# A change to a kernel

A Trainium2 kernel in raw Bass. Each change is traced through the code before it is run; then its result is given, and at the end why.

## The inputs

From the reference program:

~~~python
D_MODEL = 1024
BATCH = 1
SEQ = 256
DEPTH = 2
CHUNK = 64
Q_BLOCK = 128
EPS = 1e-6
POOL_WIDTH = D_MODEL // 4
POOL_WINDOWS = (2, 4, 8, 16)
POOL_GROUPS = len(POOL_WINDOWS)
POOL_GROUP_DIM = POOL_WIDTH // POOL_GROUPS
FOX_HEAD_DIM = 64
FOX_WIDTH = D_MODEL - POOL_WIDTH
FOX_HEADS = FOX_WIDTH // FOX_HEAD_DIM
SB_WIDTH = D_MODEL // 2
SB_HEAD_DIM = 64
SB_HEADS = SB_WIDTH // SB_HEAD_DIM
MLSTM_WIDTH = D_MODEL - SB_WIDTH
MLSTM_HEADS = 4
MLSTM_HEAD_DIM = MLSTM_WIDTH // MLSTM_HEADS
CONV_WIDTH = 4
D_FF = 7 * D_MODEL // 2
N_EXPERTS = 8
TOP_K = 2
EXPERT_ROWS = 128
EVEN_IN = POOL_WIDTH + 3 * FOX_WIDTH + FOX_HEADS
ODD_IN = 3 * SB_WIDTH + 4 * MLSTM_WIDTH + 2 * MLSTM_HEADS
kernel_name = 'hybrid_pool_fox_stickbreak_mlstm_moe_trunk'
F32 = jnp.float32
_drawn_inputs = setup_inputs
def setup_inputs(seed: int = 0) -> dict:
    key = jax.random.key(seed)
    ks = jax.random.split(key, 24)
    n_even = (DEPTH + 1) // 2
    n_odd = DEPTH // 2
    def dense(k, shape, fan_in):
        return jax.random.normal(k, shape, F32) * fan_in ** -0.5
    def gain(k, shape):
        return 1.0 + 0.1 * jax.random.normal(k, shape, F32)
    return {
        'x': jax.random.normal(ks[0], (BATCH, SEQ, D_MODEL), F32),
        'norm_mix_g': gain(ks[1], (DEPTH, D_MODEL)),
        'norm_ffn_g': gain(ks[2], (DEPTH, D_MODEL)),
        'norm_final_g': gain(ks[3], (D_MODEL,)),
        'ev_w_in': dense(ks[4], (n_even, D_MODEL, EVEN_IN), D_MODEL),
        'ev_b_forget': jax.random.uniform(ks[5], (n_even, FOX_HEADS), F32, 1.0, 6.0),
        'ev_pool_w': dense(ks[6], (n_even, POOL_GROUPS, POOL_GROUP_DIM, POOL_GROUP_DIM), POOL_GROUP_DIM),
        'ev_pool_scale': gain(ks[7], (n_even, POOL_WIDTH)),
        'ev_w_out': dense(ks[8], (n_even, D_MODEL, D_MODEL), D_MODEL),
        'ffn_w_gate': dense(ks[9], (n_even, D_MODEL, D_FF), D_MODEL),
        'ffn_w_up': dense(ks[10], (n_even, D_MODEL, D_FF), D_MODEL),
        'ffn_w_down': dense(ks[11], (n_even, D_FF, D_MODEL), D_FF),
        'od_w_in': dense(ks[12], (n_odd, D_MODEL, ODD_IN), D_MODEL),
        'od_b_igate': 0.1 * jax.random.normal(ks[13], (n_odd, MLSTM_HEADS), F32),
        'od_b_fgate': jax.random.uniform(ks[14], (n_odd, MLSTM_HEADS), F32, 3.0, 6.0),
        'od_conv_w': dense(ks[15], (n_odd, CONV_WIDTH, 2 * MLSTM_WIDTH), CONV_WIDTH),
        'od_head_norm_g': gain(ks[16], (n_odd, MLSTM_HEADS, MLSTM_HEAD_DIM)),
        'od_w_out': dense(ks[17], (n_odd, D_MODEL, D_MODEL), D_MODEL),
        'moe_w_router': dense(ks[18], (n_odd, D_MODEL, N_EXPERTS), D_MODEL),
        'moe_w_gate': dense(ks[19], (n_odd, N_EXPERTS, D_MODEL, D_FF), D_MODEL),
        'moe_w_up': dense(ks[20], (n_odd, N_EXPERTS, D_MODEL, D_FF), D_MODEL),
        'moe_w_down': dense(ks[21], (n_odd, N_EXPERTS, D_FF, D_MODEL), D_FF),
    }
def setup_inputs(seed=0):
    import zlib
    import numpy as np
    out = dict(_drawn_inputs(seed))
    spreads = {}
    factors = {'od_b_igate': 200.0}
    for name, (base, spread) in spreads.items():
        noise = np.random.default_rng([zlib.crc32(name.encode()), seed]).standard_normal(out[name].shape)
        drawn = base * np.exp(spread * noise) if base else spread * noise
        out[name] = __import__('jax').numpy.asarray(drawn.astype(out[name].dtype))
    for name, factor in factors.items():
        out[name] = (out[name] * factor).astype(out[name].dtype)
    return out
~~~

## The kernel

This version passes the check below. Parts that the changes do not touch are left out, as marked.

~~~python
from contextlib import ExitStack
import numpy as np
import concourse.bass as bass
from concourse import mybir
F32 = mybir.dt.float32
F32R = mybir.dt.float32r
I32 = mybir.dt.int32
ALU = mybir.AluOpType
ACT = mybir.ActivationFunctionType
AX = mybir.AxisListType.X
P = 128
SEQ = 256
T = SEQ // P
DM = 1024
DK = DM // P
# ... lines 16 to 18 left out
HD = 64
# ... lines 20 to 22 left out
TAPS = 4
D_FF = 7 * DM // 2
FC = 512
NCH = D_FF // FC
NE = 8
GRP = 32
NG = 3
SLOTS = NG * GRP
NQ = P // GRP
NOVER = (2 * SEQ) // (SLOTS + 1)
NITEM = NE + NOVER
# ... lines 34 to 36 left out
SPLITS = 3
# ... lines 38 to 43 left out
N_FFN = N_WO0 + WO_PIECES
# ... lines 45 to 48 left out
PARTS = ((0, 2048), (2048, 1536))
WIDTHS = tuple(width // NQ for _, width in PARTS)
DPAIRS = tuple(width // (2 * P) for _, width in PARTS)
RING = 14 * PIECE
FULLS = 23
MASKED = -1e30
ARENA = 12288
S_COLS = 720
C_ID = 0
# ... lines 58 to 62 left out
C_IOTA = 896
# ... lines 64 to 66 left out
C_BAND = C_SLOTNO + 16
# ... lines 68 to 76 left out
def constants():
# ... lines 78 to 91 left out
    for g, w in enumerate(POOL_WINDOWS):
        band = np.where((ti <= to) & (ti > to - w), 1.0 / np.minimum(to + 1, w), 0.0) - (ti == to)
        for b, blk in enumerate((band[:P, :P], band[:P, P:], band[P:, P:])):
            at = C_BAND + (3 * g + b) * P
# ... lines 96 to 101 left out
        self.uses = {}
    def fill(self, name, bank, signals=1):
        self.count[bank] += 1
        self.signals[bank] += signals
        self.uses[name] = (bank, self.count[bank], self.signals[bank])
# ... lines 107 to 111 left out
EVEN_JOBS = [EVEN_COLUMNS[c] for c in (1, 4, 7, 2, 5, 8, 3, 6, 9, 0)]
ODD_JOBS = [ODD_COLUMNS[c] for c in (0, 2, 4, 1, 3, 5) + tuple(range(6, ODD_PIECES))]
# ... lines 114 to 124 left out
FFN_ORDER = []
# ... lines 126 to 130 left out
def ends_a_fill(key):
    kind, c, h = key
# ... lines 133 to 136 left out
EXPERT_ORDER = [(kind, part, k) for part in range(len(PARTS)) for kind in "gu" for k in range(DK)]
EXPERT_ORDER += [("d", part, m) for part in range(len(PARTS)) for m in range(DPAIRS[part])]
EXPERT_PIECES = len(EXPERT_ORDER)
assert EXPERT_PIECES == 2 * FULLS
def piece_size(key):
    kind, part, _ = key
# ... lines 143 to 149 stand in the diff
        if at == RING:
            at, turn = 0, turn + 1
        assert at + piece_size(key) <= RING
        places.append((turn, at))
# ... lines 154 to 156 left out
PLACES = ring_places()
TURNS = PLACES[-1][0] + 1
FIRST_TURN = sum(turn == 0 for turn, _ in PLACES)
def held_before(j):
    turn, at = PLACES[j]
    before = (turn - 1) % TURNS
# ... lines 163 to 170 stand in the diff
        for i in range(4):
            banks.fill(("norm", j, i), i)
    banks.fill("vectors", 7)
# ... lines 174 to 230 left out
    for h in range(ML_H):
        banks.fill(("ml_t", h), h % 2)
    norm(3)
# ... lines 234 to 256 stand in the diff
    uses, bank_fills_per_item, bank_signals_per_item = plan_banks()
    with ExitStack() as ctx:
        def sb(name, shape, dt=F32):
            return ctx.enter_context(nc.sbuf_tensor(name, shape, dt))
        def sem(name):
            return ctx.enter_context(nc.semaphore(name))
        bank = [ctx.enter_context(nc.psum_tensor(f"bank{b}", [P, 512], F32)) for b in range(8)]
        s_filled = [sem(f"filled{b}") for b in range(8)]
        s_drained = [sem(f"drained{b}") for b in range(8)]
# ... lines 266 to 271 left out
        expert_used = [sem(f"expert_used{q}") for q in range(NQ)]
        def ps(use):
            return bank[uses[use][0]][:, :]
        def filled(use, item=0):
            b, _, n = uses[use]
            return s_filled[b], n + item * bank_signals_per_item[b]
        def drained(use, item=0):
            b, n, _ = uses[use]
            return s_drained[b], n + item * bank_fills_per_item[b]
        def fill_sem(use):
            return s_filled[uses[use][0]]
        def drain_sem(use):
            return s_drained[uses[use][0]]
        def open_bank(pe, use, item=0):
            b, n, _ = uses[use]
            if n > 1:
                pe.wait_ge(s_drained[b], n - 1 + item * bank_fills_per_item[b])
# ... lines 289 to 293 left out
        mix_h_at = nc.sbuf_base - DK * SEQ * 4
        mix_l = sb("mix_l", [P, DK, SEQ], F32R)
        assert nc.sbuf_base == ring_at + RING * 4
        ring = nc.alloc_sbuf_tensor_at("ring", [P, RING], F32, offset=ring_at)
# ... lines 298 to 303 stand in the diff
        vec_rows = sb("vec_rows", [V_ALL, P])
        vec = sb("vec", [P, V_ALL])
        few_rows = sb("few_rows", [16, SEQ])
        w_small = sb("w_small", [P, DK, S_ALL])
# ... lines 308 to 315 left out
        s_cols = sb("s_cols", [P, S_COLS])
        arena = sb("arena", [P, ARENA])
# ... lines 318 to 323 stand in the diff
            size = int(np.prod(shape))
            v = region[:, at:at + size]
# ... lines 326 to 330 left out
        def layout(region, *parts):
            at, out = 0, []
            for shape in parts:
                out.append(view(region, at, *shape))
                at += int(np.prod(shape))
            taken[0] = max(taken[0], at)
            return out
# ... lines 338 to 340 left out
        _, f_silu, f_v = layout(arena, (16, SEQ), (2, SEQ), (2, SEQ))
        sq, sk, sv, mk_in, mqk, mv, sb_l, sb_sp, sb_w, ml_r, ml_f = layout(
            arena, (4, SEQ), (4, SEQ), (T, 512), (4, SEQ), (8, SEQ), (T * ML_H, 129), (2, 384), (3, 384), (4, 384),
            (ML_H, SEQ), (2, SEQ))
        assert taken[0] <= ARENA
        ml_e = sb_sp
# ... lines 347 to 356 stand in the diff
            s_cols, (T, FOX_H), (T, FOX_H), (T, FOX_H), (T, FOX_H), (T, FOX_H), (FOX_H, T), (FOX_H, T), (FOX_H, T),
            (T, 2 * ML_H), (T, ML_H), (T, ML_H), (T, ML_H), (T, ML_H), (T, ML_H), (ML_H, T), (ML_H, T), (ML_H, T),
            (ML_H, T), (ML_H, T))
        (r_log, r_cmp, r_eq, r_rank, r_sel, r_max, r_e, r_sum, r_gate, r_pos, r_cnt, r_over, r_more, r_oc, r_pick,
# ... lines 361 to 365 left out
        ident = cst[:, C_ID:C_ID + P]
# ... lines 367 to 381 left out
        ht_high = sem("ht_high")
        mix_high = sem("mix_high")
# ... lines 384 to 389 stand in the diff
        hn_ready = sem("hn_ready")
        dve_step = sem("dve_step")
# ... lines 392 to 423 left out
        sel_ready = sem("sel_ready")
# ... lines 425 to 434 left out
        def used(n):
# ... lines 436 to 444 left out
            key = FFN_ORDER[n - N_FFN]
            fill = ends_a_fill(key)
            if fill is not None:
                return filled(fill)
            return ffn_piece_used, FFN_COUNTED.index(key) + 1
        def split_done(n):
# ... lines 451 to 463 stand in the diff
                    eng.wait_ge(expert_used[q], pieces)
        def make_high(act, n):
# ... lines 466 to 468 left out
            nc.scalar.activation(high[:, n % SPLITS, :], raw[:, raw_slot(n), :], ACT.Copy).then_inc(high_ready, 1)
        def make_low(dve, n):
            dve.wait_ge(high_ready, n + 1)
            nc.vector.tensor_tensor(low[:, n % SPLITS, :], raw[:, raw_slot(n), :], high[:, n % SPLITS, :].bitcast(F32),
                                    ALU.subtract).then_inc(split_ready, 1)
        class Steps:
            def __init__(self, eng, s):
                self.eng, self.s, self.n = eng, s, 0
            def mark(self, ins):
                self.n += 1
                ins.then_inc(self.s, 1)
                return self.n
            def wait(self, n):
                self.eng.wait_ge(self.s, n)
            def done(self, ins):
                self.wait(self.mark(ins))
        def job_target(job):
            _, what, idx = job
            def pairs(b):
                return b[:, :].rearrange("p (c n) -> p c n", c=2)
            cols = slice(idx * SEQ, (idx + 1) * SEQ)
# ... lines 490 to 500 left out
            dst = {"q": fq, "k": fk, "sq": sq, "sk": sk, "mq": mq_in, "mk": mk_in}[what]
# ... lines 502 to 505 left out
        def _(sp):
# ... lines 507 to 522 left out
            def expert_piece(wt, j):
                kind, part, k = EXPERT_ORDER[j]
                dst = ring[:, PLACES[j][1]:PLACES[j][1] + piece_size(EXPERT_ORDER[j])]
                if kind == "d":
                    first = PARTS[part][0] // P + 2 * k
                    return dst.rearrange("p (k f) -> p k f", k=2), columns(wt, 0, first, first + 2, DM)
                return dst.rearrange("p (k f) -> p k f", k=1), columns(wt, PARTS[part][0], k, k + 1, PARTS[part][1])
            def load_expert(wt, j):
                dst, src = expert_piece(wt[EXPERT_ORDER[j][0]], j)
# ... lines 532 to 573 left out
            n_items = sp.value_load(route_i[0:1, 0:1], min_val=NE, max_val=NITEM)
# ... lines 575 to 584 left out
        def _(pe):
# ... lines 586 to 776 left out
            for j, key in enumerate(FFN_ORDER):
                kind, c, h = key
# ... lines 779 to 872 left out
            for h in range(ML_H):
# ... lines 874 to 878 left out
                last.then_inc(fill_sem(use), 1)
# ... lines 880 to 887 left out
            open_bank(pe, "rank")
            rk = ps("rank")
            mm(rk[:, 0:NE], u_inc, r_sel[:, 0, :], start=True, stop=True)
            mm(rk[:, NE:2 * NE], ones, r_sel[:, 0, :], start=True, stop=False)
# ... lines 892 to 997 stand in the diff
            steps = Steps(act, act_step)
            def high_parts(first, count=1):
                for n in range(first, first + count):
                    make_high(act, n)
            def mix_high_part(chunk, use, scale=1.0):
                act.wait_ge(*filled(use))
                fn(mix_h[:, chunk, :], ps(use)[:, 0:SEQ], ACT.Copy, scale=scale).then_inc(mix_high, 1)
            def squares(j, added=None):
                for t in range(T):
                    for n in (2 * t, 2 * t + 1) if added else ():
                        act.wait_ge(*drained(added + (n,)))
                    fn(hn[:, t, :], x[:, t, :], ACT.Square, accum_out=ssq[:, j, t:t + 1]).then_inc(ssq_ready, 1)
                act.wait_ge(inv_ready, j + 1)
                fn(rstd[:, j, :], inv_ms[:, j, :], ACT.Sqrt).then_inc(rstd_ready, 1)
            def norm_banks(j):
                for i in range(4):
                    act.wait_ge(*filled(("norm", j, i)))
                    fn(ht_h[:, 2 * i:2 * i + 2, :], ps(("norm", j, i)).rearrange("p (k c) -> p k c", k=2),
                       ACT.Copy).then_inc(ht_high, 1)
# ... lines 1017 to 1041 left out
            for n in range(FOX_AFTER + FOX_H + 2):
                if n < len(EVEN_JOBS):
                    if n % 2:
                        act.wait_ge(*filled(("even", n)))
                        dst, scale, shape = job_target(EVEN_JOBS[n])
# ... lines 1047 to 1067 left out
            for j, (kind, c, h) in enumerate(FFN_ORDER):
                if j >= SPLITS:
                    high_parts(N_FFN + j)
                    kind, c, h = FFN_ORDER[j - SPLITS]
                    if kind == "u":
                        silu_pair(c, h)
                    kind, c, h = FFN_ORDER[j - SPLITS - 1] if j > SPLITS else ("", 0, 0)
# ... lines 1075 to 1097 left out
            for n in range(len(ODD_JOBS)):
                if n in ACT_ODD_JOBS:
                    act.wait_ge(*filled(("odd", n)))
                    dst, scale, shape = job_target(ODD_JOBS[n])
# ... lines 1102 to 1106 left out
                if n == CONV_AFTER + 4:
                    act.wait_ge(conv_ready, 8)
                    for half in range(2):
                        v = mqk[:, 4 * half:4 * half + 4, :]
                        fn(v, v, ACT.Silu).then_inc(conv_silu, 1)
            act.wait_ge(*drained("mr"))
            fn(m_em, m_em, ACT.Exp).then_inc(mem_ready, 1)
            for h in range(ML_H + 1):
                if h < ML_H:
                    act.wait_ge(me_in, h + 1)
                    fn(ml_e[:, h % 3, :], ml_e[:, h % 3, :], ACT.Exp).then_inc(me_ready, 1)
# ... lines 1118 to 1125 left out
            fn(m_rstd, m_inv, ACT.Sqrt).then_inc(mh_rstd, 1)
            high_parts(N_WO1 + SPLITS)
            for h in range(ML_H):
# ... lines 1129 to 1158 stand in the diff
                    rows = 2 - half
# ... lines 1160 to 1176 stand in the diff
            with act.Fori(NE, NITEM) as item:
                with act.If(n_items > item):
                    expert_item(item)
# ... lines 1180 to 1182 left out
        def _(pool):
            def load_gain(j, src):
                if j:
                    pool.wait_ge(hn_ready, T * j)
# ... lines 1187 to 1200 left out
            for g in range(4):
                half = slice((g % 2) * HD, (g % 2 + 1) * HD)
# ... lines 1203 to 1205 left out
            def mask_diagonals(v, mask, s):
                blocks = v.rearrange("p (b c) -> p b c", b=3)[:, 0:3:2, :]
                nc.gpsimd.tensor_tensor(blocks, blocks, mask[:, None, :].to_broadcast([P, 2, P]),
                                        ALU.mult).then_inc(s, 1)
# ... lines 1210 to 1218 left out
                if h == 0:
                    load_gain(3, w["norm_ffn_g"][1])
            for h in range(ML_H):
# ... lines 1222 to 1227 stand in the diff
            steps = Steps(dve, dve_step)
            def norm_scale(j):
                dve.wait_ge(ssq_ready, T * (j + 1))
                steps.done(V.tensor_scalar(inv_ms[:, j, :], ssq[:, j, :], 1.0 / DM, EPS, ALU.mult, ALU.add))
# ... lines 1232 to 1236 left out
                for t in range(T):
                    V.scalar_tensor_tensor(hn[:, t, :], x[:, t, :], rstd[:, j, t:t + 1], g_row[:, :], ALU.mult,
                                           ALU.mult).then_inc(hn_ready, 1)
            def norm_banks(j):
                for i in range(4):
                    dve.wait_ge(ht_high, 4 * j + i + 1)
                    V.tensor_tensor(ht_l[:, 2 * i:2 * i + 2, :], ps(("norm", j, i)).rearrange("p (k c) -> p k c", k=2),
                                    ht_h[:, 2 * i:2 * i + 2, :].bitcast(F32), ALU.subtract).then_inc(
                                        drain_sem(("norm", j, i)), 1)
            def copy_rows(use, width):
                rows = use + "_rows"
# ... lines 1248 to 1257 left out
            def drain_job(stage, jobs, n):
                dve.wait_ge(*filled((stage, n)))
                dst, scale, shape = job_target(jobs[n])
                V.tensor_scalar(dst, shape(ps((stage, n))), scale, None, ALU.mult).then_inc(
                    drain_sem((stage, n)), 1)
            def add_to_x(names):
                for n, use in enumerate(names):
                    t, nh = n // 2, n % 2
                    quarter = x[:, t, nh * 512:(nh + 1) * 512]
# ... lines 1267 to 1395 left out
            def conv_chunk(k):
                src = mq_in[:, k, :] if k < 4 else mk_in[:, k - 4, :]
                dst = mqk[:, k, :]
# ... lines 1399 to 1401 left out
                for d in range(1, TAPS):
                    steps.wait(n)
                    ins = V.scalar_tensor_tensor(dst[:, d:], src[:, 0:SEQ - d], tap(TAPS - 1 - d), dst[:, d:],
# ... lines 1405 to 1450 left out
            for h in range(ML_H + 1):
# ... lines 1452 to 1459 left out
                if h:
# ... lines 1461 to 1472 left out
                    last.then_inc(drain_sem(use), 1)
# ... lines 1474 to 1479 left out
            for t in range(T):
# ... lines 1481 to 1483 left out
                V.tensor_tensor(ml_h[:, t, :], ml_h[:, t, :], ml_o[:, t, :], ALU.mult).then_inc(md_ready, 1)
            low_parts(N_WO1 + SPLITS)
            for h in range(ML_H):
                mix_low_part(4 + h, ("ml_t", h), FOX_H // 2 + SB_H // 2 + h + 1, vec[:, V_HEAD + h:V_HEAD + h + 1])
            add_to_x([("wout", 1, n) for n in range(4)])
# ... lines 1489 to 1500 stand in the diff
            dve.wait_ge(*filled("router"))
            V.tensor_copy(r_log, ps("router")[:, 0:T * NE].rearrange("p (t e) -> p t e", t=T)).then_inc(
                drain_sem("router"), 1)
            dve.wait_ge(*drained("router"))
            steps.done(V.tensor_reduce(r_max, r_log, AX, ALU.max))
            V.tensor_tensor(r_e, r_log, r_max.to_broadcast([P, T, NE]), ALU.subtract).then_inc(r_in, 1)
# ... lines 1507 to 1524 left out
            V.tensor_copy(r_cnt[:, 0, :], ps("rank")[:, 2 * NE:3 * NE])
            V.tensor_tensor(r_pos, ps("rank")[:, 0:T * NE].rearrange("p (t e) -> p t e", t=T), r_sel,
# ... lines 1527 to 1536 stand in the diff
            steps.done(V.tensor_tensor_scan(r_oc, ones[:, 0:NE], r_over, 0.0, ALU.mult, ALU.add))
            steps.done(V.tensor_scalar(r_eidf[:, 0:1], r_oc[:, NE - 1:NE], float(NE), None, ALU.add))
            steps.done(V.tensor_tensor(r_oc, r_oc, r_over, ALU.subtract))
# ... lines 1540 to 1545 left out
            for table, values_of in ((pos_i, r_pos), (gate_i, r_gate)):
# ... lines 1547 to 1553 left out
                steps.done(V.tensor_reduce(table[:, NE:NE + NEXTRA, :], prod, AX, ALU.add))
            steps.done(V.tensor_tensor(r_pick, r_pick, cst[:, None, C_EID:C_EID + NE].to_broadcast([P, NEXTRA, NE]),
                                       ALU.mult))
# ... lines 1557 to 1591 stand in the diff
                V.scalar_tensor_tensor(hn[:, t, :], x[:, t, :], rstd[:, 4, t:t + 1], g_row[:, :], ALU.mult,
                                       ALU.mult).then_inc(out_ready, 1)
# ... lines 1594 to 1611 left out
~~~

## The check

Each version is built for the chip and then run in the instruction-level simulator with its race detector on. The run must end, and the outputs must be finite and agree with the reference within bounds. A version can fail by a data race, a semaphore race, a deadlock, NaN or inf, wrong values, a read of memory that it has not written, or a refusal by the build. The simulator fills memory that was never written with NaN and refuses most reads of bytes that still belong to an earlier tile. The race detector takes semaphore waits and drains, with what follows from them, as order. Queue order serves between TensorE's matmuls and transposes, except in the row-tile case below; on another engine it does not order a compute instruction's write after an earlier compute instruction's read, whatever the distance. It also counts as data races, when nothing orders them, two engines on one PSUM bank and 32-partition quadrant, reads included; two matmuls from different row tiles of one tiling mode into one bank and quadrant; and two Pool instructions in which different Q7 cores both read or both write the same 16 partitions, the cores being counted from each operand's start partition. A wait on an engine's compute instruction covers its earlier compute instructions. Most reads of SBUF or PSUM bytes last written under another tensor's name are refused, padding included.

## Change 1, to the kernel above

~~~diff
--- before.py
+++ after.py
@@ -143,7 +143,9 @@
     return PIECE if kind == "d" else PARTS[part][1]
 def ends_a_product(key):
     kind, part, k = key
-    return k == (DPAIRS[part] if kind == "d" else DK) - 1
+    if kind == "d":
+        return (part, k) == (len(PARTS) - 1, DPAIRS[part] - 1)
+    return k == DK - 1
 def ring_places():
     at, turn, places = 0, 0, []
     for key in EXPERT_ORDER:
@@ -163,8 +165,9 @@
     return max(i for i, (t, a) in enumerate(PLACES)
                if t == before and a < at + piece_size(EXPERT_ORDER[j]) and a + piece_size(EXPERT_ORDER[i]) > at)
 EXPERT_COUNTED = [k for k in EXPERT_ORDER if not ends_a_product(k)]
-TURN_BANKS = {("mt", p, r): 6 + (NG * p + r) % 2 for p in range(len(PARTS)) for r in range(NG)}
-TURN_AT = 2
+DN = DM // NQ
+FIRST_ITEMS = NE // 2
+GATHERED = FIRST_ITEMS * SLOTS
 def plan_banks():
     banks = Banks()
     def norm(j):
@@ -234,23 +237,21 @@
     banks.fill("router_rows", 5)
     banks.fill("router", 4)
     banks.fill("rank", 5)
-    for half in range(2):
-        banks.fill(("gather0", half), 6 + half)
+    for k in range(DK):
+        banks.fill(("gather", 0, k), k)
+    for k in range(DK):
+        banks.fill(("gather", 1, k), 6 + k % 2)
     before = list(banks.count), list(banks.signals)
     for half in range(2):
-        banks.fill(("sgt", half), 6 + half)
+        banks.fill(("sgt", half), 7)
     for part in range(len(PARTS)):
         for r in range(NG):
             banks.fill(("mg", part, r), r, NQ)
             banks.fill(("mu", part, r), NG + r, NQ)
-            banks.fill(("mt", part, r), TURN_BANKS["mt", part, r])
-    for part in range(len(PARTS)):
-        for r in range(NG):
-            banks.fill(("md", part, r), NG * part + r, NQ)
-    for half in range(2):
-        banks.fill(("gather", half), 6 + half)
-    for n in range(4):
-        banks.fill(("mc", n), NG + n)
+    for b in range(2):
+        banks.fill(("md", b), 6 + b, NQ)
+    for q in range(NQ):
+        banks.fill(("mc", q), NG + q)
     per_item = [[a - b for a, b in zip(*pair)] for pair in zip((banks.count, banks.signals), before)]
     return banks.uses, *per_item
 def build_trunk(nc, x_d, w, cst_d, out_d):
@@ -298,6 +299,7 @@
         x = sb("x", [P, T, DM])
         hn = sb("hn", [P, T, DM])
         ht_h = sb("ht_h", [P, DK, SEQ], F32R)
+        ht_at = nc.sbuf_base - DK * SEQ * 4
         ht_l = sb("ht_l", [P, DK, SEQ], F32R)
         cst = sb("cst", [P, C_BAND])
         g_row = sb("g_row", [P, DM])
@@ -318,6 +320,11 @@
         arena_at = nc.sbuf_base - ARENA * 4
         f_act_h = nc.alloc_sbuf_tensor_at("f_act_h", [P, 8, SEQ], F32R, offset=arena_at)
         f_act_l = nc.alloc_sbuf_tensor_at("f_act_l", [P, 8, SEQ], F32R, offset=arena_at + 8 * SEQ * 4)
+        sel_all = nc.alloc_sbuf_tensor_at("sel_all", [P, T, NE * SLOTS], F32R,
+                                          offset=arena_at + (NE + 2) * DK * SLOTS * 4)
+        expert_rows = nc.alloc_sbuf_tensor_at("expert_rows", [P, 2 * DK * SEQ], F32, offset=ht_at)
+        hn_h = ht_h[:, :, :].rearrange("p (t k) c -> p t (k c)", t=T)
+        hn_l = ht_l[:, :, :].rearrange("p (t k) c -> p t (k c)", t=T)
         mq_in = nc.alloc_sbuf_tensor_at("mq_in", [P, 4, SEQ], F32, offset=mix_h_at + 4 * SEQ * 4)
         taken = [0, 0]
         def view(region, at, *shape):
@@ -347,10 +354,10 @@
         ml_w = sb_w
         ml_h = hn[:, :, 0:512]
         ml_o = hn[:, :, 512:1024]
-        xg, sel, sel_q, sgt, m_silu, m_act, m_act_t, y_first, y_e = layout(
-            arena, (DK, SLOTS), (T, SLOTS), (T, NQ * SLOTS), (NG, SEQ), (NG, 512), (NG, 512), (D_FF // P, SLOTS),
-            (NG, 512), (NG, 512))
-        assert taken[0] <= ARENA
+        xg_all, xg, m_act_t, sel, sel_q, sgt = layout(
+            arena, (NE + 1, DK * SLOTS), (DK, SLOTS), (NG, D_FF // P, GRP), (T, SLOTS), (T, NQ * SLOTS), (NG, SEQ))
+        assert taken[0] <= ARENA and T * NE * SLOTS <= NG * D_FF // P * GRP
+        m_silu, m_act, y_e = layout(expert_rows, (NG, 512), (NG, 512), (NG, DN))
         taken[0] = 0
         (fu, fe, flf, fnlf, fcum, fmax, fsum, finv, mu, me, ml_lf, m_rn_f, m_an, m_em, m_den, m_rden, m_ssq, m_inv,
          m_rstd) = layout(
@@ -384,6 +391,16 @@
         fact_high = sem("fact_high")
         fact_ready = sem("fact_ready")
         down_begun = sem("down_begun")
+        hn_high = sem("hn_high")
+        hn_split = sem("hn_split")
+        all_sel_ready = sem("all_sel_ready")
+        past_xg_zero = sem("past_xg_zero")
+        xg_ready = sem("xg_ready")
+        over_sel_ready = sem("over_sel_ready")
+        over_gathered = sem("over_gathered")
+        over_xg_ready = sem("over_xg_ready")
+        gated_ready = sem("gated_ready")
+        turned_ready = sem("turned_ready")
         ssq_ready = sem("ssq_ready")
         inv_ready = sem("inv_ready")
         rstd_ready = sem("rstd_ready")
@@ -451,13 +468,13 @@
             return split_ready, n + 1
         def product(key):
             kind, part, _ = key
-            return ("m" + kind, part)
+            return ("md", 1) if kind == "d" else ("m" + kind, part, NG - 1)
         def expert_landed(j, item):
             return expert_full[j % FULLS], 16 * (j // FULLS + 1) + item * (16 * EXPERT_PIECES // FULLS)
         def wait_expert_used(eng, j, item):
             key = EXPERT_ORDER[j]
             if ends_a_product(key):
-                eng.wait_ge(*filled(product(key) + (NG - 1,), item))
+                eng.wait_ge(*filled(product(key), item))
             else:
                 pieces = nc.sync.snap(len(EXPERT_COUNTED) * item + EXPERT_COUNTED.index(key) + 1)
                 for q in range(NQ):
@@ -892,106 +909,127 @@
             mm(rk[:, NE:2 * NE], u_inc, r_sel[:, 1, :], start=False, stop=True)
             mm(rk[:, 2 * NE:3 * NE], ones, r_sel[:, 0, :], start=True, stop=False)
             mm(rk[:, 2 * NE:3 * NE], ones, r_sel[:, 1, :], start=False, stop=True).then_inc(fill_sem("rank"), 1)
-            def tiled(products, part, key, lhs, rhs, first, width, item):
-                last_piece = ends_a_product(key)
-                for r in range(NG):
-                    use = products + (r,)
-                    if first:
-                        open_bank(pe, use, item)
-                    for q in range(NQ):
-                        ins = mm(ps(use)[q * GRP:(q + 1) * GRP, 0:width], lhs(r, q), rhs(q), start=first,
-                                 stop=last_piece)
-                        if last_piece:
-                            ins.then_inc(fill_sem(use), 1)
-                        elif r == NG - 1:
-                            ins.then_inc(expert_used[q], 1)
             def expert_gate_up(j, item):
                 key = EXPERT_ORDER[j]
                 kind, part, k = key
                 width = WIDTHS[part]
                 at = PLACES[j][1]
+                weights = ring[:, at:at + NQ * width].rearrange("p (b q i) -> p q b i", q=NQ, i=GRP)
                 pe.wait_ge(*expert_landed(j, item))
-                tiled(product(key), part, key, lambda r, q: xg[:, k, r * GRP:(r + 1) * GRP],
-                      lambda q: ring[:, at + q * width:at + (q + 1) * width], k == 0, width, item)
+                for r in range(NG):
+                    use = ("m" + kind, part, r)
+                    if k == 0:
+                        open_bank(pe, use, item)
+                    for q in range(NQ):
+                        ins = mm(ps(use)[q * GRP:(q + 1) * GRP, 0:width], xg[:, k, r * GRP:(r + 1) * GRP],
+                                 weights[:, q, :, :], start=k == 0, stop=k == DK - 1)
+                        if k == DK - 1:
+                            ins.then_inc(fill_sem(use), 1)
+                        elif r == NG - 1:
+                            ins.then_inc(expert_used[q], 1)
             def expert_down(j, item):
                 key = EXPERT_ORDER[j]
                 _, part, m = key
                 at = PLACES[j][1]
                 first = PARTS[part][0] // P + 2 * m
+                ends = ends_a_product(key)
                 pe.wait_ge(*expert_landed(j, item))
-                tiled(product(key), part, key, lambda r, q: m_act_t[:, first + q % 2, r * GRP:(r + 1) * GRP],
-                      lambda q: ring[:, at + (q % 2) * DM + q // 2 * 512:at + (q % 2) * DM + q // 2 * 512 + 512],
-                      m == 0, 512, item)
-            def act_transposes(part, r, item):
-                use = ("mt", part, r)
+                for r in range(NG):
+                    if j == 4 * DK and r != 1:
+                        open_bank(pe, ("md", r // 2), item)
+                    out = ps(("md", r // 2))[:, r % 2 * DN:(r % 2 + 1) * DN]
+                    for c in range(2):
+                        for q in range(NQ):
+                            ins = mm(out[q * GRP:(q + 1) * GRP, :], m_act_t[:, r, first + c, :],
+                                     ring[:, at + c * DM + q * DN:at + c * DM + (q + 1) * DN],
+                                     start=j == 4 * DK and c == 0, stop=ends and c == 1)
+                            if ends and c and r:
+                                ins.then_inc(fill_sem(("md", r // 2)), 1)
+                            elif c and r == NG - 1:
+                                ins.then_inc(expert_used[q], 1)
+            def turned_selection(half, item):
+                use = ("sgt", half)
                 open_bank(pe, use, item)
-                pe.wait_ge(*drained(("mu", part, r), item))
-                for j in range(WIDTHS[part] // P):
-                    last = nc.tensor.transpose(ps(use)[:, j * P:(j + 1) * P], m_act[:, r, j * P:(j + 1) * P], ident)
+                for r in ((0, 1), (2,))[half]:
+                    for t in range(T):
+                        at = (r % 2 * T + t) * P
+                        last = nc.tensor.transpose(ps(use)[:, at:at + P], sel_q[:, t, r * P:(r + 1) * P], ident)
                 last.then_inc(fill_sem(use), 1)
-            def turned_selection(item):
+            def gather(half, k):
+                use = ("gather", half, k)
+                open_bank(pe, use)
+                for t in range(T):
+                    for part in (hn_h, hn_l):
+                        last = mm(ps(use)[:, 0:GATHERED], part[:, t, k * P:(k + 1) * P],
+                                  sel_all[:, t, half * GATHERED:(half + 1) * GATHERED],
+                                  start=t == 0 and part is hn_h, stop=t == T - 1 and part is hn_l)
+                last.then_inc(fill_sem(use), 1)
+            def combine(item):
+                for b in range(2):
+                    pe.wait_ge(*drained(("md", b), item))
                 for half in range(2):
-                    use = ("sgt", half)
-                    open_bank(pe, use, item)
-                    for r in ((0, 1), (2,))[half]:
-                        for t in range(T):
-                            at = (r % 2 * T + t) * P
-                            last = nc.tensor.transpose(ps(use)[:, at:at + P], sel_q[:, t, r * P:(r + 1) * P], ident)
-                    last.then_inc(fill_sem(use), 1)
-            def gather(name, item):
-                for half in range(2):
-                    use = (name, half)
-                    open_bank(pe, use, item)
-                    for k in range(4):
-                        for t in range(T):
-                            last = mm(ps(use)[:, k * SLOTS:(k + 1) * SLOTS],
-                                      hn[:, t, (half * 4 + k) * P:(half * 4 + k + 1) * P], sel[:, t, :],
-                                      start=t == 0, stop=t == T - 1)
-                    last.then_inc(fill_sem(use), 1)
-            def combine(item):
-                for r in range(NG):
-                    pe.wait_ge(*drained(("md", 1, r), item))
+                    pe.wait_ge(*drained(("sgt", half), item))
                 for t in range(T):
                     for r in range(NG):
-                        for nh in range(2):
-                            use = ("mc", 2 * t + nh)
-                            if r == 0:
+                        for q in range(NQ):
+                            use = ("mc", q)
+                            if t == 0 and r == 0:
                                 open_bank(pe, use, item)
-                            rows = slice(nh * 2 * GRP, (nh + 1) * 2 * GRP)
-                            last = mm(ps(use), sgt[rows, r, t * P:(t + 1) * P], y_e[rows, r, :], start=r == 0,
-                                      stop=r == NG - 1)
-                            if r == NG - 1:
+                            rows = slice(q * GRP, (q + 1) * GRP)
+                            last = mm(ps(use)[:, t * DN:(t + 1) * DN], sgt[rows, r, t * P:(t + 1) * P], y_e[rows, r, :],
+                                      start=r == 0, stop=r == NG - 1)
+                            if t == T - 1 and r == NG - 1:
                                 last.then_inc(fill_sem(use), 1)
-            def expert_item(item):
-                for half in range(2):
-                    b, n, _ = uses[("gather", half)]
-                    pe.wait_ge(s_drained[b], n - bank_fills_per_item[b] + item * bank_fills_per_item[b])
+            def expert_item(item, first=False):
                 for j, key in enumerate(EXPERT_ORDER):
                     kind, part, k = key
-                    if key == ("g", 0, 1):
-                        turned_selection(item)
-                    for p, before in ((0, "g"), (1, "d")):
-                        if (kind, part) == (before, 1 - p) and TURN_AT <= k < TURN_AT + NG:
-                            act_transposes(p, k - TURN_AT, item)
                     if kind == "d":
-                        if k == 0:
-                            for r in range(NG):
-                                pe.wait_ge(*drained(("mt", part, r), item))
+                        if key == ("d", 0, 0):
+                            pe.wait_ge(turned_ready, 2 * NG * item + NG)
+                        if key == ("d", 1, 0):
+                            pe.wait_ge(turned_ready, 2 * NG * item + 2 * NG)
                         expert_down(j, item)
                     else:
                         expert_gate_up(j, item)
-                pe.wait_ge(sel_ready, item + 2)
-                gather("gather", item)
-                combine(item)
-            pe.wait_ge(sel_ready, 1)
-            gather("gather0", 0)
-            with pe.Fori(0, NE) as item:
+                    if first and j < DK:
+                        gather(1, j)
+                    if key == ("g", 0, 1) and not first:
+                        combine(item - 1)
+                    if key == ("u", 0, 0):
+                        pe.wait_ge(sel_ready, item + 1)
+                        turned_selection(0, item)
+                    if key == ("u", 0, 3):
+                        turned_selection(1, item)
+            def gather_extra(item):
+                pe.wait_ge(over_sel_ready, item - NE + 1)
+                pe.wait_ge(*drained(("md", 1), item - 1))
+                for half in range(2):
+                    if half:
+                        pe.wait_ge(over_xg_ready, 2 * (item - NE) + half)
+                    for k in range(4):
+                        for t in range(T):
+                            last = mm(bank[7][:, k * SLOTS:(k + 1) * SLOTS],
+                                      hn[:, t, (half * 4 + k) * P:(half * 4 + k + 1) * P], sel[:, t, :],
+                                      start=t == 0, stop=t == T - 1)
+                    last.then_inc(over_gathered, 1)
+                pe.wait_ge(over_xg_ready, 2 * (item - NE) + 2)
+            pe.wait_ge(hn_split, 1)
+            pe.wait_ge(all_sel_ready, T)
+            for k in range(DK):
+                gather(0, k)
+            pe.wait_ge(all_sel_ready, 2 * T)
+            pe.wait_ge(xg_ready, 1)
+            expert_item(0, True)
+            with pe.Fori(1, NE) as item:
+                pe.wait_ge(xg_ready, item + 1)
                 expert_item(item)
             pe.wait_ge(route_ready, 1)
             n_items = pe.value_load(route_i[0:1, 0:1], min_val=NE, max_val=NITEM)
             with pe.Fori(NE, NITEM) as item:
                 with pe.If(n_items > item):
+                    gather_extra(item)
                     expert_item(item)
+            combine(n_items - 1)
         @block.scalar
         def _(act):
             fn = nc.scalar.activation
@@ -1129,30 +1167,27 @@
                 mix_high_part(4 + h, ("ml_t", h), vec[:, V_HEAD + h:V_HEAD + h + 1])
             squares(3, ("wout", 1))
             norm_banks(3)
+            act.wait_ge(*filled("router_rows"))
+            act.wait_ge(hn_ready, T * 4)
+            fn(hn_h, hn[:, :, :], ACT.Copy).then_inc(hn_high, 1)
             act.wait_ge(r_in, 1)
             fn(r_e, r_e, ACT.Exp).then_inc(r_exp, 1)
-            def gathered_rows(name, item):
-                for half in range(2):
-                    use = (name, half)
-                    act.wait_ge(*filled(use, item))
-                    fn(xg[:, 4 * half:4 * half + 4, :], ps(use)[:, 0:4 * SLOTS].rearrange("p (k c) -> p k c", k=4),
-                       ACT.Copy).then_inc(drain_sem(use), 1)
+            def gathered_rows(half, k):
+                use = ("gather", half, k)
+                act.wait_ge(*filled(use))
+                fn(xg_all[:, half * FIRST_ITEMS:(half + 1) * FIRST_ITEMS, k * SLOTS:(k + 1) * SLOTS],
+                   ps(use)[:, 0:GATHERED].rearrange("p (i s) -> p i s", i=FIRST_ITEMS), ACT.Copy).then_inc(
+                       drain_sem(use), 1)
             def gate_silu(part, item):
                 for r in range(NG):
                     use = ("mg", part, r)
                     act.wait_ge(*filled(use, item))
                     fn(m_silu[:, r, 0:WIDTHS[part]], ps(use)[:, 0:WIDTHS[part]], ACT.Silu).then_inc(drain_sem(use), 1)
-            def turned_acts(part, item):
-                blocks = WIDTHS[part] // P
-                first = PARTS[part][0] // P
-                for r in range(NG):
-                    use = ("mt", part, r)
-                    act.wait_ge(*filled(use, item))
-                    dst = m_act_t[:, first:first + NQ * blocks, r * GRP:(r + 1) * GRP]
-                    fn(dst.rearrange("p (i j) c -> p j i c", i=NQ),
-                       ps(use)[:, 0:blocks * P].rearrange("p (j i c) -> p j i c", j=blocks, i=NQ),
-                       ACT.Copy).then_inc(drain_sem(use), 1)
-            def expert_item(item):
+            def expert_item(item, first=False):
+                if first:
+                    for k in range(DK):
+                        gathered_rows(1, k)
+                gate_silu(0, item)
                 for half in range(2):
                     use = ("sgt", half)
                     act.wait_ge(*filled(use, item))
@@ -1160,17 +1195,17 @@
                     fn(sgt[:, 2 * half:2 * half + rows, :],
                        ps(use)[:, 0:rows * SEQ].rearrange("p (r c) -> p r c", r=rows), ACT.Copy).then_inc(
                            drain_sem(use), 1)
-                gate_silu(0, item)
-                turned_acts(0, item)
                 gate_silu(1, item)
-                turned_acts(1, item)
-                for r in range(NG):
-                    use = ("md", 0, r)
+                for b in range(2):
+                    use = ("md", b)
                     act.wait_ge(*filled(use, item))
-                    fn(y_first[:, r, :], ps(use), ACT.Copy).then_inc(drain_sem(use), 1)
-                gathered_rows("gather", item)
-            gathered_rows("gather0", 0)
-            with act.Fori(0, NE) as item:
+                    rows = 2 - b
+                    fn(y_e[:, 2 * b:2 * b + rows, :], ps(use)[:, 0:rows * DN].rearrange("p (r c) -> p r c", r=rows),
+                       ACT.Copy).then_inc(drain_sem(use), 1)
+            for k in range(0, DK, 2):
+                gathered_rows(0, k)
+            expert_item(0, True)
+            with act.Fori(1, NE) as item:
                 expert_item(item)
             act.wait_ge(route_ready, 1)
             n_items = act.value_load(route_i[0:1, 0:1], min_val=NE, max_val=NITEM)
@@ -1222,6 +1257,9 @@
                 pool.wait_ge(*drained(("ml_s", h)))
                 mask_diagonals(ml_w[:, h % 4, :], u_inc, mw_masked)
             load_gain(4, w["norm_final_g"])
+            pool.wait_ge(hn_high, 1)
+            nc.gpsimd.tensor_tensor(hn_l, hn[:, :, :], hn_h.bitcast(F32), ALU.subtract).then_inc(hn_split, 1)
+            nc.gpsimd.memset(xg_all[:, NE, :], 0.0).then_inc(past_xg_zero, 1)
         @block.vector
         def _(dve):
             V = nc.vector
@@ -1489,12 +1527,24 @@
             def one_hot(item):
                 for t in range(T):
                     pos = pos_i[:, bass.ds(item, 1), t]
-                    V.tensor_scalar(sel[:, t, :], cst[:, C_IOTA:C_IOTA + SLOTS], pos, None, ALU.is_equal)
                     slot = cst[:, C_IOTA:C_IOTA + SLOTS].rearrange("p (r s) -> p r s", r=NG)
                     last = V.tensor_scalar(sel_q[:, t, :].rearrange("p (r q s) -> p r q s", r=NG, q=NQ),
                                            slot[:, :, None, :].to_broadcast([P, NG, NQ, GRP]), pos,
                                            gate_i[:, bass.ds(item, 1), t], ALU.is_equal, ALU.mult)
                 last.then_inc(sel_ready, 1)
+            def one_hot_extra(item):
+                for t in range(T):
+                    last = V.tensor_scalar(sel[:, t, :], cst[:, C_IOTA:C_IOTA + SLOTS], pos_i[:, bass.ds(item, 1), t],
+                                           None, ALU.is_equal)
+                last.then_inc(over_sel_ready, 1)
+            def one_hot_first(half):
+                items = slice(half * FIRST_ITEMS, (half + 1) * FIRST_ITEMS)
+                for t in range(T):
+                    out = sel_all[:, t, half * GATHERED:(half + 1) * GATHERED]
+                    V.tensor_tensor(out.rearrange("p (i s) -> p i s", i=FIRST_ITEMS),
+                                    cst[:, None, C_IOTA:C_IOTA + SLOTS].to_broadcast([P, FIRST_ITEMS, SLOTS]),
+                                    r_pos[:, t, items, None].to_broadcast([P, FIRST_ITEMS, SLOTS]),
+                                    ALU.is_equal).then_inc(all_sel_ready, 1)
             norm_scale(3)
             norm_banks(3)
             copy_rows("router", NE)
@@ -1527,10 +1577,21 @@
                             ALU.mult).then_inc(drain_sem("rank"), 1)
             dve.wait_ge(*drained("rank"))
             steps.done(V.tensor_scalar(r_pos, r_pos, -1.0, None, ALU.add))
+            one_hot_first(0)
+            one_hot_first(1)
             for t in range(T):
                 V.tensor_copy(pos_i[:, 0:NE, t], r_pos[:, t, :])
                 steps.done(V.tensor_copy(gate_i[:, 0:NE, t], r_gate[:, t, :]))
-            one_hot(0)
+            for k in range(1, DK, 2):
+                use = ("gather", 0, k)
+                dve.wait_ge(*filled(use))
+                V.tensor_copy(xg_all[:, 0:FIRST_ITEMS, k * SLOTS:(k + 1) * SLOTS],
+                              ps(use)[:, 0:GATHERED].rearrange("p (i s) -> p i s", i=FIRST_ITEMS)).then_inc(
+                                  drain_sem(use), 1)
+            for k in range(DK):
+                dve.wait_ge(*drained(("gather", 0, k)))
+            V.tensor_copy(xg.rearrange("p k s -> p (k s)"), xg_all[:, 0, :]).then_inc(xg_ready, 1)
+            dve.wait_ge(all_sel_ready, 2 * T)
             V.tensor_scalar(r_over, r_cnt[:, 0, :], SLOTS + 0.5, None, ALU.is_gt)
             steps.done(V.tensor_scalar(r_more, r_cnt[:, 0, :], 2 * SLOTS + 0.5, None, ALU.is_gt))
             steps.done(V.tensor_tensor(r_over, r_over, r_more, ALU.add))
@@ -1557,35 +1618,58 @@
             steps.done(V.tensor_reduce(r_eidf[:, 1:1 + NEXTRA], r_pick, AX, ALU.add))
             V.tensor_copy(route_i[0:1, 0:1 + NEXTRA], r_eidf[0:1, 0:1 + NEXTRA]).then_inc(route_ready, 1)
             def gated(part, item):
+                width, first = WIDTHS[part], PARTS[part][0] // P
+                blocks = width // GRP
                 for r in range(NG):
                     use = ("mu", part, r)
                     dve.wait_ge(*drained(("mg", part, r), item))
                     dve.wait_ge(*filled(use, item))
-                    V.tensor_tensor(m_act[:, r, 0:WIDTHS[part]], m_silu[:, r, 0:WIDTHS[part]],
-                                    ps(use)[:, 0:WIDTHS[part]], ALU.mult).then_inc(drain_sem(use), 1)
-            def expert_item(item):
-                for half in range(2):
-                    dve.wait_ge(*filled(("sgt", half), item))
-                one_hot(item + 1)
+                    V.tensor_tensor(m_act[:, r, 0:width], m_silu[:, r, 0:width], ps(use)[:, 0:width],
+                                    ALU.mult).then_inc(drain_sem(use), 1)
+                for r in range(NG):
+                    dve.wait_ge(*drained(("mu", part, r), item))
+                    V.transpose(m_act_t[:, r, first:first + blocks, :].rearrange("p b c -> p (b c)"),
+                                m_act[:, r, 0:width]).then_inc(turned_ready, 1)
+            def add_contributions(item):
+                for q in range(NQ):
+                    use = ("mc", q)
+                    cols = x[:, :, q * DN:(q + 1) * DN]
+                    dve.wait_ge(*filled(use, item))
+                    V.tensor_tensor(cols, cols, ps(use).rearrange("p (t c) -> p t c", t=T), ALU.add).then_inc(
+                        drain_sem(use), 1)
+            def expert_item(item, first=False):
+                if not first:
+                    add_contributions(item - 1)
+                    for half in range(2):
+                        dve.wait_ge(*filled(("sgt", half), item - 1))
+                one_hot(item)
                 gated(0, item)
                 gated(1, item)
-                for r in range(NG):
-                    use = ("md", 1, r)
-                    dve.wait_ge(*drained(("md", 0, r), item))
-                    dve.wait_ge(*filled(use, item))
-                    V.tensor_tensor(y_e[:, r, :], y_first[:, r, :], ps(use), ALU.add).then_inc(drain_sem(use), 1)
-                for n in range(4):
-                    t, nh = n // 2, n % 2
-                    use = ("mc", n)
-                    quarter = x[:, t, nh * 512:(nh + 1) * 512]
-                    dve.wait_ge(*filled(use, item))
-                    V.tensor_tensor(quarter, quarter, ps(use), ALU.add).then_inc(drain_sem(use), 1)
-            with dve.Fori(0, NE) as item:
+            def next_rows(item, first=False):
+                if first:
+                    for k in range(DK):
+                        dve.wait_ge(*drained(("gather", 1, k)))
+                    dve.wait_ge(past_xg_zero, 1)
+                V.tensor_copy(xg.rearrange("p k s -> p (k s)"), xg_all[:, bass.ds(item + 1, 1), :].rearrange(
+                    "p o c -> p (o c)")).then_inc(xg_ready, 1)
+            def rows_extra(item):
+                one_hot_extra(item)
+                for half in range(2):
+                    dve.wait_ge(over_gathered, 2 * (item - NE) + half + 1)
+                    V.tensor_copy(xg[:, 4 * half:4 * half + 4, :],
+                                  bank[7][:, 0:4 * SLOTS].rearrange("p (k s) -> p k s", k=4)).then_inc(over_xg_ready, 1)
+            expert_item(0, True)
+            next_rows(0, True)
+            with dve.Fori(1, NE) as item:
                 expert_item(item)
+                next_rows(item)
             n_items = dve.value_load(route_i[0:1, 0:1], min_val=NE, max_val=NITEM)
+            dve.wait_ge(xg_ready, NE + 1)
             with dve.Fori(NE, NITEM) as item:
                 with dve.If(n_items > item):
+                    rows_extra(item)
                     expert_item(item)
+            add_contributions(n_items - 1)
             V.memset(r_max, 0.0).then_inc(experts_done, 1)
             norm_scale(4)
             for t in range(T):
~~~

### Trace

1. The hunks, in order.
   - `ends_a_product`: only the last down piece now ends a product, so EXPERT_COUNTED grows. TURN_BANKS goes. DN = 256, FIRST_ITEMS = 4, GATHERED = 384.
   - `plan_banks`: gather 0 on banks 0-7, gather 1 on banks 6 and 7, sgt twice on bank 7, md on banks 6 and 7, mc on banks 3-6. The mt fills go.
   - SBUF: `sel_all` is placed over the arena, `expert_rows` over ht_h and ht_l, and hn_h/hn_l are views of ht. The layout is new.
   - Ten semaphores are added. `product` and `wait_expert_used` change.
   - PE: strided weight columns, down products with two r groups in one bank, no PE turns of activations, combine delayed by one item.
   - ACT: writes hn_h, drains gathers, runs gate_silu(0) then gate_silu(1) with only sgt between, and writes y_e.
   - Pool: hn_l and the zero row.
   - DVE: one-hots, `V.transpose` in place of the PE turns, next_rows, late additions.

2. Space and overlay. The arena layout is 6912 + 768 + 2688 + 192 + 768 + 768 = 12096 words, under 12288. `sel_all` starts at word 10*768 = 7680, where m_act_t starts, and takes 1536 of its 2688 words. `expert_rows` uses 1536 + 1536 + 768 = 3840 of 4096. Could m_silu overwrite hn_h while gather 1 reads it? In item 0 ACT runs `gathered_rows(1, k)` for all eight k, each waiting on the gather's fill, before gate_silu(0). That closes it. m_act_t over sel_all follows the mu fills, which PE issues after the gathers.

3. The activation layout. `weights` takes "(b q i) -> q b i", so quarter q, block b, column i is feature 128b + 32q + i. The 32x32 block transpose puts that value at partition 32q + i of block b. Part 0 gives 512/32 = 16 blocks and part 1 gives 12, in all 28 = D_FF/128. The indices agree. The operands of `V.transpose` are SBUF with both dimensions multiples of 32, which is legal.

4. Counts. xg_ready reaches 1 before item 0, and next_rows(0..7) brings it to 9. DVE waits for NE + 1 = 9, and PE for at most 8 in the fixed items. turned_ready gains 3 per part, and PE waits for 6*item + 3 and 6*item + 6. md: r = 1 signals md0 four times and r = 2 signals md1 four times, matching NQ. No stall appears here. Banks 3-6 pass from mu and md0 to mc and back through open_bank; gather_extra on bank 7 waits for md1 of item - 1 and leaves after over_xg_ready. These close.

5. m_silu across parts. ACT writes `m_silu[:, r, 0:WIDTHS[part]]` in both parts, the same words. DVE's gated(0) reads m_silu[:, r] in the product that drains ("mu", 0, r). What keeps gate_silu(1, item) from overwriting r before that read?
   - ACT waits on `filled(("mg", 1, r))` only. Its work between the two calls waits on the sgt fills.
   - PE fills mg part 1 in pieces j = 16..23. open_bank for it waits on bank r's drain, which is ("mg", 0, r), signalled by ACT itself.
   - sgt opens bank 7, which ACT drains. `sel_ready >= item + 1` comes from one_hot(item), which DVE issues before gated(0).
   - The first PE wait on a mu(0) drain is the opening of ("mu", 1, r), at j = 24, after mg(1) has been filled.
   - expert_landed depends on DMA and, for ring reuse, on expert_used and product fills, all signalled by PE.

   In the old code ACT ran turned_acts(0) between the two calls. That waited for the mt fill, and PE's act_transposes waited for `drained(("mu", part, r))`. This chain was removed with mt, and no new wait replaces it.

   So DVE's read of m_silu part 0 and ACT's write of part 1 are unordered, already in item 0. Columns 0:384 are shared by both parts. This is a data race on every schedule that the detector examines by order, even if the DVE read usually finishes many pieces earlier.

6. m_act across parts. In gated(0) DVE multiplies into m_act for r = 0..2, then transposes m_act into m_act_t, each transpose incrementing turned_ready. gated(1) then writes m_act[:, r, 0:384]. Is the write held behind the transposes' reads? DVE waits for drained mg(1, r), an ACT signal, and filled mu(1, r). PE opens mu(1, r) after drained mu(0, r), which comes from the multiplication and precedes the transposes. PE first looks at turned_ready before ("d", 0, 0), after all mu(1) fills. So no wait covers the part 0 transposes. The check states that queue order does not order a write after an earlier read on this engine. This is a second unordered pair, also in item 0.

7. The transposes of part 0 and the waits in their own loop: `dve.wait_ge(*drained(("mu", part, r), item))` covers the read of m_act after the write, so that direction closes. m_act_t across items: the next item's transposes follow add_contributions(item - 1), which waits for mc, filled by PE after its down products. It closes.

8. Down accumulation. md0 holds r = 0 in columns 0:256 and r = 1 in 256:512, on the same four quadrants. At j = 32 r = 0 starts, adds c = 1, then r = 1 issues start=True in the same bank and quadrants. The Trainium skill's PSUM page says that such a first matmul clears the written bits of the whole bank on its quadrants, and that the other open group's next matmul then overwrites. At j = 33 r = 0 arrives with start=False and bits clear, so the first piece's two chunks, 256 of 3584 features, are lost for slots 0-31 of every item. The body of `mm` is left out, but start is what opens every group here. On a chip this would give finite wrong values.

9. The other new accesses. combine reads y_e and sgt after drained md and sgt. ACT rewrites sgt for the next item only after that item's sgt fill, which PE issues after combine(item - 1), so it closes. In combine each bank's t = 0 group ends before t = 1 starts, so the bits clear no open group. xg is rewritten in next_rows after gated(1), whose mu(1) fills follow all PE reads of xg.

10. Ranking. The m_silu race (step 5) and the m_act race (step 6) stand in item 0 and do not depend on timing. The lost partial sums (step 8) also seem certain. No build refusal or stall was found. The forecast is a data race, with wrong values behind it.

Verdict before the run: it fails with a data race (chance of passing: 4 in 100).

### Result

The version failed with a data race.

~~~text
RaceCondition: Single-core race (core 0)
WRITE(expert_rows_53) without proper synchronization with prior op READ(expert_rows_53) which is DVE instruction #477, but this WRITE is only synchronized with DVE instructions through #476.
Prior Instruction I-10888 : DVE TensorTensor wait:S[filled3]>=29 out=[dt.float32@expert_rows_53_set+1536:[[4096, 128], [1, 512]]] in=[dt.float32@expert_rows_53_set:[[4096, 128], [1, 512]], dt.float32@bank3_set:[[512, 128], [1, 512]]] op=AluOpType.mult  update:S[drained3]++1
Current Instruction I-9753 : ACT Activation wait:S[filled0]>=35 out=[dt.float32@expert_rows_53_set:[[4096, 128], [1, 384]]] in=[dt.float32@bank0_set:[[512, 128], [1, 384]], 0, 1, 0] func=ActivationFunctionType.Silu  update:S[drained0]++1
~~~

## Trying a fix

Step 5 found it: ACT's 384-column Silu from bank0 is `gate_silu(1)` overwriting `m_silu`, while DVE #477, gated(0) draining bank3, lies past the covered #476. Step 6 names the same slip on `m_act`; step 8's second start in md0 is mended too.

~~~diff
--- before.py
+++ after.py
@@ -943,5 +943,5 @@
                             ins = mm(out[q * GRP:(q + 1) * GRP, :], m_act_t[:, r, first + c, :],
                                      ring[:, at + c * DM + q * DN:at + c * DM + (q + 1) * DN],
-                                     start=j == 4 * DK and c == 0, stop=ends and c == 1)
+                                     start=j == 4 * DK and c == 0 and r != 1, stop=ends and c == 1)
                             if ends and c and r:
                                 ins.then_inc(fill_sem(("md", r // 2)), 1)
@@ -1182,4 +1182,6 @@
                 for r in range(NG):
                     use = ("mg", part, r)
+                    if part:
+                        act.wait_ge(*drained(("mu", 0, r), item))
                     act.wait_ge(*filled(use, item))
                     fn(m_silu[:, r, 0:WIDTHS[part]], ps(use)[:, 0:WIDTHS[part]], ACT.Silu).then_inc(drain_sem(use), 1)
@@ -1621,4 +1623,6 @@
                 width, first = WIDTHS[part], PARTS[part][0] // P
                 blocks = width // GRP
+                if part:
+                    dve.wait_ge(turned_ready, 2 * NG * item + NG)
                 for r in range(NG):
                     use = ("mu", part, r)
~~~

ACT now writes each part 1 row after the product that read part 0, and DVE rewrites `m_act` after three transposes. Neither signal depends on part 1, so no cycle appears. In md0, r = 1 finds bits that r = 0's start cleared and overwrites once. The risks are a simulator that treats an unstarted group otherwise, and a further unordered pair in left-out lines or in the extra items. A pass is more likely than not. Chance of passing: 72 in 100.

The patched version stopped with an error in the simulator.

~~~text
RuntimeError: I-7171: start=False matmul into bank6 outside an open accumulation group in that PSUM bank (none started, already stopped, or the data belongs to another group): missing start=True?
~~~

### A second try, on top of the first

The run names no race now: it stops in the simulator before any such report, so the waits are not refuted, but the md part of the first patch fell short. I-7171 is a `start=False` matmul into bank6, which holds md0. At j = 32 r = 0 opens columns 0:256, and the patch lets r = 1 enter columns 256:512 without a start; in the last down piece r = 0's stop then comes before r = 1's `start=False` matmuls. With its start restored, r = 1 would clear r = 0's written bits, as step 8 says. The fault is the change's packing of two interleaved groups into one bank. One repair gives each r a bank. Banks 6 and 7 hold r = 0 and r = 2; bank 0 is idle once ACT drains ("mg", 1, 0), and the next item opens it through the drain count, so r = 1 goes there.

~~~diff
--- before.py
+++ after.py
@@ -249,6 +249,6 @@
             banks.fill(("mg", part, r), r, NQ)
             banks.fill(("mu", part, r), NG + r, NQ)
-    for b in range(2):
-        banks.fill(("md", b), 6 + b, NQ)
+    for r, b in enumerate((6, 0, 7)):
+        banks.fill(("md", r), b, NQ)
     for q in range(NQ):
         banks.fill(("mc", q), NG + q)
@@ -469,5 +469,5 @@
         def product(key):
             kind, part, _ = key
-            return ("md", 1) if kind == "d" else ("m" + kind, part, NG - 1)
+            return ("md", NG - 1) if kind == "d" else ("m" + kind, part, NG - 1)
         def expert_landed(j, item):
             return expert_full[j % FULLS], 16 * (j // FULLS + 1) + item * (16 * EXPERT_PIECES // FULLS)
@@ -936,14 +936,14 @@
                 pe.wait_ge(*expert_landed(j, item))
                 for r in range(NG):
-                    if j == 4 * DK and r != 1:
-                        open_bank(pe, ("md", r // 2), item)
-                    out = ps(("md", r // 2))[:, r % 2 * DN:(r % 2 + 1) * DN]
+                    if j == 4 * DK:
+                        open_bank(pe, ("md", r), item)
+                    out = ps(("md", r))[:, 0:DN]
                     for c in range(2):
                         for q in range(NQ):
                             ins = mm(out[q * GRP:(q + 1) * GRP, :], m_act_t[:, r, first + c, :],
                                      ring[:, at + c * DM + q * DN:at + c * DM + (q + 1) * DN],
-                                     start=j == 4 * DK and c == 0 and r != 1, stop=ends and c == 1)
-                            if ends and c and r:
-                                ins.then_inc(fill_sem(("md", r // 2)), 1)
+                                     start=j == 4 * DK and c == 0, stop=ends and c == 1)
+                            if ends and c:
+                                ins.then_inc(fill_sem(("md", r)), 1)
                             elif c and r == NG - 1:
                                 ins.then_inc(expert_used[q], 1)
@@ -966,6 +966,6 @@
                 last.then_inc(fill_sem(use), 1)
             def combine(item):
-                for b in range(2):
-                    pe.wait_ge(*drained(("md", b), item))
+                for r in range(NG):
+                    pe.wait_ge(*drained(("md", r), item))
                 for half in range(2):
                     pe.wait_ge(*drained(("sgt", half), item))
@@ -1003,5 +1003,5 @@
             def gather_extra(item):
                 pe.wait_ge(over_sel_ready, item - NE + 1)
-                pe.wait_ge(*drained(("md", 1), item - 1))
+                pe.wait_ge(*drained(("md", NG - 1), item - 1))
                 for half in range(2):
                     if half:
@@ -1199,10 +1199,8 @@
                            drain_sem(use), 1)
                 gate_silu(1, item)
-                for b in range(2):
-                    use = ("md", b)
+                for r in range(NG):
+                    use = ("md", r)
                     act.wait_ge(*filled(use, item))
-                    rows = 2 - b
-                    fn(y_e[:, 2 * b:2 * b + rows, :], ps(use)[:, 0:rows * DN].rearrange("p (r c) -> p r c", r=rows),
-                       ACT.Copy).then_inc(drain_sem(use), 1)
+                    fn(y_e[:, r, :], ps(use)[:, 0:DN], ACT.Copy).then_inc(drain_sem(use), 1)
             for k in range(0, DK, 2):
                 gathered_rows(0, k)
~~~

Every down group now starts and stops alone in its bank's quadrants. Each r signals its fill four times and ACT drains it once, so banks 0, 6 and 7 keep their counts per item, and combine waits for all three. PE waits at bank 0 only for ACT's part 1 Silu, which closes no cycle. No SBUF word is added. What remains is a race or a wrong value behind the stop, mainly in the extra items. Chance of passing: 77 in 100.

The patched version passed the check.

The run confirms the three mends together; none was tested alone, nor on a chip. They cure the faults. Bank 0 does not keep its count per item: it takes three fills instead of two, so the next item's `("mg", 0, 0)` also waits for ACT's drain of `("md", 1)`. The `turned_ready` wait asks more than needed: all three part 0 transposes precede part 1's first product, though row r needs only the first r + 1. Part 1's Silu loses its overlap with part 0's product of the same r, and the packing of two down groups in one bank is given up. The printed code shows no further place to mend.

## Why change 1 failed

The deciding rule is the check's own: semaphore waits and drains, with what follows from them, give order, and here the fill wait of `gate_silu(1, item)` orders ACT behind PE, not behind DVE's read. Before the change `turned_acts(0, item)` protected these lines. It stood between the two Silu calls and waited for the mt fills, which PE issued after `drained(("mu", part, r), item)`.

The Trainium skill's architecture page calls unsynchronised access by two engines a real hazard, so a chip could lose the part 0 values if DVE lagged; not run.

The down products break a second rule. By the skill's PSUM page a start clears the written bits of its whole bank on the quadrants written, so two groups open there cannot both start. Leaving out the second start would suit those bits, but the simulator also wants r = 1's `start=False` matmuls inside an open group in that PSUM bank, and in the last down piece r = 0 has already stopped. Before the change each down group had a bank to itself.

The trace in hindsight. Step 5 decided it: the same words, the same two engines and the removed mt chain.

Step 6's second pair was not reported, since the run ended first. The patched version orders it with `dve.wait_ge(turned_ready, 2 * NG * item + NG)`.

Step 8's loss of 256 of 3584 features for slots 0-31 was never run to a comparison. The first try's run stopped on a `start=False` matmul outside an open group, which is the simulator's rule for groups and not the loss itself. That rule also refuses data that belongs to another group, so whether the loss would have reached the comparison is not shown. The loss rests on the left-out body of `mm` and on the PSUM page. The patched version rules it out with banks 6, 0 and 7 for the three groups.

The first result confirms step 5 only.

To carry over. When a change removes a stage between two writes of a reused buffer, list the waits that stage carried and find which one ordered the second write after the other engine's read of the first. When a change packs accumulation groups into the same bank and quadrant, check also that one group stops before the next starts.
